# A change to a kernel

A Trainium2 kernel in raw Bass. Each change is traced through the code before it is run; then its result is given, and at the end why.

## The inputs

From the reference program:

~~~python
D_MODEL = 1024
BATCH = 1
SEQ = 512
DEPTH = 2
GRID_W = 64
CTX_LEN = 256
CONV_DIM = 512
CONV_K = 31
ML_HEADS = 4
ML_HEAD_DIM = 128
ML_DIM = ML_HEADS * ML_HEAD_DIM
ML_CHUNK = 128
MLA_HEADS = 8
QK_NOPE = 64
QK_ROPE = 32
V_HEAD = 64
Q_LORA = 768
KV_LORA = 256
ROPE_THETA = 10000.0
ROPE_FREQ = QK_ROPE // 4
MLA_SCALE = (QK_NOPE + QK_ROPE) ** -0.5
Q_BLOCK = 128
D_FF = 4 * D_MODEL
N_BRANCH = 3
LN_EPS = 1e-5
COLS = (2 * CONV_DIM, 3 * ML_DIM, ML_DIM, 4 * ML_HEADS, Q_LORA, KV_LORA, QK_ROPE, N_BRANCH * D_MODEL)
IN_SPLITS = tuple(int(s) for s in np.cumsum(COLS)[:-1])
N_IN = int(sum(COLS))
OFF_GIF = COLS[0] + COLS[1] + COLS[2]
DEPTH_2 = 1
PLE_DIM = 256
D_MIX = D_MODEL
W_GRP = D_MIX // 4
N_HEADS_GRP = 4
HEAD_DIM = W_GRP // N_HEADS_GRP
GMLP_CHUNK = 128
RGLRU_CONV = 4
RGLRU_C = 8.0
HGRN_CHUNK = 64
POOL_WINDOWS = (2, 4, 8, 16)
D_FF_2 = 2816
FFN_CONV = 3
EPS = 1e-6
COLS_A = 2 * W_GRP
COLS_B = 2 * W_GRP
COLS_C = 4 * W_GRP
COLS_D = W_GRP
OFF_B = COLS_A
def setup_inputs(seed=0):
    out = dict(first_inputs(seed))
    for name, value in second_inputs(seed + 1).items():
        if name != "x":
            out[name + "_2"] = value
    return out
def setup_inputs(seed=0):
    import zlib
    import numpy as np
    out = dict(_drawn_inputs(seed))
    spreads = {}
    factors = {'ctx': 6.951,
     'c_ctx': 6.052,
     'b_mod': 5.621,
     'b_dw': 8.0,
     'conv_norm_g': 8.0,
     'conv_norm_b': 8.0,
     'mlstm_norm_g': 8.0,
     'q_norm_g': 8.0,
     'w_uq': 8.0,
     'kv_norm_g': 8.0,
     'w_ukv': 3.712,
     'w_mla_out': 3.668,
     'b_out': 8.0,
     'b1': 8.0,
     'b2': 8.0,
     'norm1_g_2': 3.866,
     'a_ln_g_2': 128.163,
     'a_ln_b_2': 125.559,
     'b_ba_2': 154.335,
     'b_bx_2': 58.915,
     'c_norm_g_2': 86.627,
     'norm2_g_2': 13.272,
     'ffn_conv_b_2': 13.236,
     'norm3_g_2': 200.0,
     'final_g_2': 24.188,
     'a_bs_2': 17.13,
     'b_conv_b_2': 20.849,
     'd_scale_2': 13.355,
     'p_2': 8.0,
     'w_pe_2': 8.0,
     'w_pg_2': 8.0}
    for name, (base, spread) in spreads.items():
        noise = np.random.default_rng([zlib.crc32(name.encode()), seed]).standard_normal(out[name].shape)
        drawn = base * np.exp(spread * noise) if base else spread * noise
        out[name] = jnp.asarray(drawn.astype(out[name].dtype))
    for name, factor in factors.items():
        out[name] = (out[name] * factor).astype(out[name].dtype)
    return out
~~~

## The kernel

This version passes the check below. Parts that the changes do not touch are left out, as marked.

~~~python
from contextlib import ExitStack
import numpy as np
import concourse.bass as bass
from concourse import mybir
F32 = mybir.dt.float32
F32R = mybir.dt.float32r
I32 = mybir.dt.int32
ALU = mybir.AluOpType
ACT = mybir.ActivationFunctionType
AX = mybir.AxisListType
P = 128
D = 1024
KT = D // P
TX, TC = 512, 256
T = TX + TC
NTX, NT = TX // P, T // P
DEPTH = 2
ALPHA = (2 * DEPTH) ** 0.25
# ... lines 19 to 22 left out
MLA_HEADS, NOPE, ROPE, VH = 8, 64, 32, 64
PAIRS = MLA_HEADS // 2
QH = NOPE + ROPE
# ... lines 26 to 36 left out
MOD_FIRST = 16
# ... lines 38 to 45 left out
        self.sem, self.before = sem, 0
    def at(self, k):
        return self.before + k
# ... lines 49 to 59 left out
def parts(width):
    return [(a, min(a + 512, width)) for a in range(0, width, 512)]
# ... lines 62 to 64 left out
    ident = np.eye(P, dtype=np.float32)
# ... lines 66 to 78 left out
        axis, half, k = d // (2 * f), d // f % 2, d % f
# ... lines 80 to 132 left out
        for name, src, at in tile:
# ... lines 134 to 152 left out
def plan_weights(core, a):
    runs, core.runs = [], {}
    def add(name, groups, loads, body=4, split=True, looped=True, kts=None):
        before = runs[-1] if runs else None
        run = Run(name, before.first + before.groups if runs else 0, groups, loads, body,
                  [split] * body if isinstance(split, bool) else split,
                  before.split_first + before.split_total if runs else 0,
                  looped and groups // body >= 3 and split in (True, False), kts)
        runs.append(run)
        core.runs[name] = run
# ... lines 163 to 175 left out
    for l in range(DEPTH):
# ... lines 177 to 187 left out
        def heads(slot, i, q, l=l, uq=tiled(a["w_uq"][l]), ukv=tiled(a["w_ukv"][l])):
# ... lines 189 to 196 left out
            heads_in, lo, size = (4, NOPE, ROPE) if kind == "rope" else (2, 0, NOPE)
# ... lines 198 to 220 left out
    core.run_list = runs
    core.n_groups = runs[-1].first + runs[-1].groups
def load_weights(core, sp, upto):
    for run in core.run_list:
        lo, hi = max(core.loaded, run.first) - run.first, min(upto, run.first + run.groups) - run.first
# ... lines 226 to 251 left out
    core.loaded = max(core.loaded, min(upto, core.n_groups))
# ... lines 253 to 266 left out
    at = order.index(q) - LEAD
    if isinstance(i, int) and i == 0 and at < 0:
        split = [r.first + g for r in core.run_list for g in range(r.groups) if r.split[g % r.body]]
        at = split.index(run.first + q) - LEAD
# ... lines 271 to 303 left out
def bodies(eng, n, before=0):
# ... lines 305 to 312 left out
    at = order.index(q) + LEAD
# ... lines 314 to 323 left out
def bank(core, b, width):
    return core.ps[:, b * 512:b * 512 + width]
def gemm(core, f, width=T):
    return bank(core, 2 * f, width)
def product(core, pe, run, i, q, use, f, high, low, kts=KT, width=T, first=True, last=True, m=P, ready=None, cuts=None, between=None, late=0, ks=None, done=True):
# ... lines 329 to 337 left out
    def with_high(k):
        if ready is not None:
            ready(k)
        for a, b, at in cuts:
            to = out[:, at:at + b - a]
# ... lines 343 to 345 left out
        for a, b, at in cuts:
# ... lines 347 to 355 left out
        mm = with_low(k)
    for k in later:
        with_high(k)
        mm = with_low(k)
    if done:
        mm.then_inc((core.weights_used if done is True else done).sem, 1)
def paired_products(core, pe, run, q, use, f, high, low, ready, width=T, cuts=None, between=None):
# ... lines 363 to 367 left out
    def with_high(g, k):
        for a, b, at in cuts:
            to = outs[g][:, at:at + b - a]
# ... lines 371 to 373 left out
        for a, b, at in cuts:
# ... lines 375 to 384 left out
        mm = with_low(0, k)
# ... lines 386 to 391 left out
        if between is not None and k in between:
# ... lines 393 to 395 left out
        mm = with_low(1, k)
# ... lines 397 to 431 left out
        mm = part(0, 0, k, low, last=(k == KT - 1))
# ... lines 433 to 436 left out
        mm = part(1, 1, k, high, last=(k == behind - 1))
# ... lines 438 to 447 left out
def view(core, at, n, width=T):
# ... lines 449 to 459 left out
F_KTOK, F_MLA = 6144, 9216
# ... lines 461 to 468 left out
def col(core, name, k=0, n=1):
# ... lines 470 to 472 left out
        self.core, self.source = core, a["first_modulation"]
# ... lines 474 to 476 left out
        self.sums = bank(core, 7, 4 * KT)
        self.rows = core.arena[:, 9472:9472 + KT * P].rearrange("p (n c) -> p n c", c=P)
# ... lines 479 to 481 left out
        self.made, self.copied, self.turned, self.ready = (core.flag("first_mod_" + n) for n in (
            "rows_made", "rows_copied", "rows_turned", "ready"))
# ... lines 484 to 520 left out
    core.tokens_in = [core.flag(f"tokens_loaded{k}") for k in range(KT)]
    core.constants_in, core.vectors_in, cond_in = (core.flag(n + "_loaded") for n in ("constants", "vectors", "conditions"))
    core.cleared, cond_ready = core.flag("rows_cleared"), core.flag("conditions_ready")
# ... lines 524 to 579 left out
        mm = pe.matmul(sums[:, 4 * pair:4 * pair + 4], rows(pair), core.cond_pick, start=True, stop=True)
    return mm
def mod_finish(core, dve, l, lo, hi, sums):
    added, mod = core.flag("mod_added"), core.mod[l]
# ... lines 584 to 587 left out
    for at in (8, 32):
# ... lines 589 to 595 left out
        self.core, self.high, self.low = core, high, low
# ... lines 597 to 629 left out
class Modulated(Features):
# ... lines 631 to 636 left out
    def make_high(self, act, tiles=range(KT), free=None):
        for k in tiles:
            if free is not None:
                free(k)
            for j, a, b in self.spans:
                ins = act.activation(self.high[:, k, a:b], self.core.x[:, k, a:b], ACT.Identity, scale=self.scale(k, j),
                                     bias=self.shift(k, j))
            ins.then_inc(self.high_made.sem, 1)
            if k in self.act_tiles:
                self.wait(act, k - 2)
                for j, a, b in self.spans:
                    ins = act.activation(self.tmp[:, k % 2, a:b], self.core.x[:, k, a:b], ACT.Identity, scale=self.scale(k, j),
                                         bias=self.shift(k, j))
                ins.then_inc(self.made_by_act.sem, 1)
    def make_low(self, dve, tiles=range(KT), free=None):
        for k in range(tiles[0], tiles[-1] + 2):
            if k in tiles and k not in self.act_tiles:
                if k >= 2:
                    self.wait(dve, k - 2)
                for j, a, b in self.spans:
                    ins = dve.tensor_scalar(self.tmp[:, k % 2, a:b], self.core.x[:, k, a:b], self.scale(k, j),
# ... lines 658 to 661 left out
    def make_low_in_turn(self, dve, k):
        if k >= 2:
            self.wait(dve, k - 2)
        for j, a, b in self.spans:
            ins = dve.tensor_scalar(self.tmp[:, k % 2, a:b], self.core.x[:, k, a:b], self.scale(k, j), self.shift(k, j), ALU.mult,
# ... lines 667 to 694 left out
        mm = pe.matmul(out[:, a:b], core.ones[rows, :], partial[rows, a:b], start=True, stop=True)
# ... lines 696 to 702 left out
        self.rd, self.both = [slice(0, 4), slice(32, 36)], slice(0, 36)
GATES = T + 272
def project_stage(core, l, seam=None):
    nc, both = core.nc, l == 0
# ... lines 707 to 716 left out
    gates, rows = Gates(core), view(core, A_VA, 4)
# ... lines 718 to 733 left out
        core.u.modulate(l, 0, 1, T, tmp, act_tiles=())
# ... lines 735 to 738 left out
    width = {"conv": wx, "o": wx, "cq": wx, "ckv": T, "small": T}
# ... lines 740 to 929 left out
    def _(dve):
# ... lines 931 to 970 left out
        def gate_rows():
# ... lines 972 to 1009 left out
            args = lambda ins: ins.then_inc(args_ready.sem, 2)
# ... lines 1011 to 1070 left out
class SquareSum:
    def __init__(self, core, dve, tmp):
        self.nc, self.dve, self.tmp, self.total, self.step = core.nc, dve, tmp, core.square_sum, core.flag("square_step")
        self.nc.vector.memset(self.total, 0.0).then_inc(self.step.sem, 1)
    def add(self, x, n, before=0):
        self.dve.wait_ge(self.step.sem, self.step.at(2 * n + 1) + 2 * before)
        self.nc.vector.tensor_tensor(self.tmp, x, x, ALU.mult).then_inc(self.step.sem, 1)
        self.dve.wait_ge(self.step.sem, self.step.at(2 * n + 2) + 2 * before)
        self.nc.vector.tensor_tensor(self.total, self.total, self.tmp, ALU.add).then_inc(self.step.sem, 1)
class TokenScale:
    def __init__(self, core, rstd, half, squares, count=D, name="token"):
        self.core, self.rstd, self.half, self.squares, self.count = core, rstd, half, squares, count
        self.summed, self.logged, self.step = (core.flag(f"{name}_{n}") for n in ("summed", "logged", "step"))
    def sum(self, pe):
        total = self.core.flag("square_step")
        pe.wait_ge(total.sem, total.at(0))
        pe.matmul(self.squares, self.core.ones, self.core.square_sum, start=True, stop=True).then_inc(self.summed.sem, 1)
# ... lines 1088 to 1106 left out
def attention_stage(core, l):
    nc, both = core.nc, l == 0
# ... lines 1109 to 1111 left out
    kr_and_one, one_row = core.ranks[NOPE:QH + 1, R_GIF:R_GIF + T], core.ranks[QH:QH + 1, R_GIF:R_GIF + T]
    keys_of = [core.free[:, h * T:(h + 1) * T] for h in range(MLA_HEADS)]
    queries = [core.free[:, at:at + PAIRS * T].rearrange("p (f t) -> p f t", t=T) for at in (F_MLA, 8 * T)]
    out = queries[0]
    values = core.ranks[:, 0:NT * MLA_HEADS * VH].rearrange("p (n h e) -> p n h e", n=NT, e=VH)
    at = NT * MLA_HEADS * VH
    probs = [core.ranks[:, at + n * TX:at + (n + 1) * TX] for n in range(4)]
    sums = [core.ranks[:, at + (4 + j) * TX:at + (5 + j) * TX] for j in range(2)]
    ctx_sums = [core.rope[:, j * TC:(j + 1) * TC] for j in range(2)]
    round_keys, round_queries = ([tile[:, j, 0:T] for j in range(2)] for tile in (core.ring_high, core.ring_low))
    raw, mixed = [keys_of[4 + r] for r in range(2)], [keys_of[6 + r] for r in range(2)]
    rot = core.conv[NOPE:QH, SPARE:SPARE + TX]
    mod_rows = core.conv[:, SPARE + TX:SPARE + TX + P]
# ... lines 1125 to 1140 stand in the diff
    conv_total, conv_norm = gemm(core, 3, wz), {n: core.flag("at_conv_" + n) for n in (
        "spread_summed", "copied", "totals_ready", "centered", "squared", "logged", "step", "scaled")}
    c = conv_norm
    steps = ["kr", "perm0", "perm1", "k0", "k1", "k2", "k3"] + [f"v{t}" for t in range(NT - 1)]
    last_use = {"qr0": ("rope", 0), "qr1": ("rope", 1), f"v{NT - 1}": ("kv", 1)} | {f"qn{p}": ("nope", p) for p in range(PAIRS)}
# ... lines 1146 to 1152 stand in the diff
    def projected(eng, name):
        if name in last_use:
            eng.wait_ge(core.weights_used.sem, group_done(core, run, *at_group(*last_use[name])))
        else:
            eng.wait_ge(s["projected"].sem, s["projected"].at(steps.index(name) + 1))
    items = NT + 1 if both else NT
    steps_of = [(p, i) for p in range(PAIRS) for i in range(items)]
    units = [(j, r) for j in range(2) for r in range(NTX)] + ([(j, NTX) for j in range(2)] if both else [])
    units_of = {1: (0, 1), 2: (2, None), 3: (3, 4), 4: (5, None), 5: (6, 7), 6: (8, 9)} if both else {i: (2 * i - 2, 2 * i - 1) for i in range(1, 5)}
    row_sets, closings = (2, 2) if both else (1, 1)
# ... lines 1163 to 1176 stand in the diff
    def _(sp):
        prefetch(core, sp, f"heads{l}")
    @block.tensor
    def _(pe):
        def weights(kind, n):
            return core.ring[:, landed(core, pe, run, *at_group(kind, n)), :]
        def queries_of(kind, n, name):
            w = weights(kind, n)[:, 0:6 * P].rearrange("p (k c) -> p k c", c=P)
            for a, b in parts(wq):
# ... lines 1186 to 1188 left out
        def turn_mods(b):
            pe.wait_ge(mod_copied.sem, mod_copied.at(b + 1))
# ... lines 1191 to 1202 left out
        def conv_totals(n):
            pe.wait_ge(c["copied"].sem, c["copied"].at(n))
# ... lines 1205 to 1227 left out
        def unit(p, u):
            j, r = units[u]
            n = p * len(units) + u
# ... lines 1231 to 1239 stand in the diff
                                   start=True, stop=True, skip_group_check=True)
            else:
                for c in range(NT - NTX):
                    mm = pe.matmul(rough[:, c * TC:(c + 1) * TC], round_queries[j][0:QH, TX + c * P:TX + (c + 1) * P],
                                   round_keys[j][0:QH, TX:T], start=True, stop=True, skip_group_check=True)
            mm.then_inc(s["rough_scored"].sem, 1)
        def turn_rows(p, ctx):
# ... lines 1247 to 1253 stand in the diff
            if p:
                pe.wait_ge(s["even_copied"].sem, s["even_copied"].at(p + 3))
                pe.wait_ge(s["odd_copied"].sem, s["odd_copied"].at(p + 3))
            else:
                pe.wait_ge(c["step"].sem, c["step"].at(2))
            for a, b in parts(T):
# ... lines 1260 to 1290 left out
        def score(g, j):
            p, i = steps_of[g]
            if g:
                pe.wait_ge(s["exp_ready"].sem, s["exp_ready"].at(2 * g - 1 + j))
# ... lines 1295 to 1297 left out
            copied = s["odd_rows_copied" if j else "rows_copied"]
            if i == 0:
                pe.wait_ge(copied.sem, copied.at(row_sets * p + 1))
                if j == 0:
                    pe.wait_ge(s["kr_copied"].sem, s["kr_copied"].at(2 * p + 2))
            if i < NT:
                mm = pe.matmul(scores[j], keys_of[2 * p + j][0:QH + 1, i * P:(i + 1) * P], queries[j][0:QH + 1, p, 0:TX],
                               start=True, stop=True)
            else:
                pe.wait_ge(copied.sem, copied.at(row_sets * p + 2))
                for x in range(NT - NTX):
                    mm = pe.matmul(scores[j][:, x * TC:(x + 1) * TC], keys_of[2 * p + j][0:QH + 1, TX + x * P:TX + (x + 1) * P],
                                   queries[j][0:QH + 1, p, TX:T], start=True, stop=True, skip_group_check=True)
            mm.then_inc(s["scored"].sem, 1)
        def total(p, ctx):
# ... lines 1313 to 1318 stand in the diff
                source, to = (ctx_sums[j], last_totals if last_ctx else totals[:, 0:TC]) if ctx else (sums[j], totals)
                mm = pe.matmul(to[j * VH:(j + 1) * VH, :], core.ones[:, 0:VH], source, start=True, stop=True, skip_group_check=True)
            mm.then_inc(s["totaled"].sem, 1)
        def attend(g):
            p, i = steps_of[g]
            n = p * closings
            pe.wait_ge(s["exp_ready"].sem, s["exp_ready"].at(2 * g + 2))
            if g == 0:
                pe.wait_ge(s["v_copied"].sem, s["v_copied"].at(3))
# ... lines 1328 to 1351 stand in the diff
                if g == 1:
                    pe.wait_ge(s["v_copied_by_act"].sem, s["v_copied_by_act"].at(3))
                unit(p + 1, first)
            score(g, 1)
            if g:
# ... lines 1357 to 1372 stand in the diff
    def _(act):
        def raw_queries(r):
            projected(act, f"qr{r}")
            act.activation(raw[r][:, 0:wq], spot(f"qr{r}")[:, 0:wq], ACT.Copy, scale=MLA_SCALE).then_inc(s["raw_copied"].sem, 1)
        def exponent(g, j):
            p, i = steps_of[g]
            act.wait_ge(s["scored"].sem, s["scored"].at(2 * g + j + 1))
            if g >= 2:
                act.wait_ge(s["attended"].sem, s["attended"].at(g - 1))
                before, at = steps_of[g - 2]
                act.wait_ge(s["added"].sem, s["added"].at(adds_until(before, at, j)))
            act.activation(probs[(2 * g + j) % 4], scores[j], ACT.Exp).then_inc(s["exp_ready"].sem, 1)
        def rounded_queries(p, j):
            act.activation(round_queries[j][0:QH, 0:wq], queries[j][0:QH, p, 0:wq], ACT.Copy).then_inc(s["rounded"].sem, 1)
        def rounded_keys(p, j):
            act.wait_ge(s["kr_copied"].sem, s["kr_copied"].at(2 * p + j + 1))
            act.activation(round_keys[j][0:QH, :], keys_of[2 * p + j][0:QH, :], ACT.Copy).then_inc(s["rounded"].sem, 1)
        def rounded(p, j):
            act.wait_ge(s["rough_scored"].sem, s["rough_scored"].at(p * len(units)))
            rounded_queries(p, j)
            rounded_keys(p, j)
# ... lines 1394 to 1403 stand in the diff
        def spread_copy(n):
            act.wait_ge(c["spread_summed"].sem, c["spread_summed"].at(n))
            act.activation(partial[:, 0:wz], conv_total, ACT.Copy).then_inc(c["copied"].sem, 1)
# ... lines 1407 to 1412 left out
        for p in range(PAIRS):
            if p == 1:
                spread_copy(2)
            elif p == 2:
# ... lines 1417 to 1433 left out
        for p in range(PAIRS):
# ... lines 1435 to 1439 left out
            act.activation(keys_of[2 * p][0:NOPE, :], spot(f"k{p}")[0:NOPE, :], ACT.Copy).then_inc(s["even_copied"].sem, 1)
# ... lines 1441 to 1445 left out
        for t in range(1, NT, 2):
# ... lines 1447 to 1449 left out
            act.activation(values[:, t].rearrange("p h e -> p (h e)"), v_bank(t), ACT.Copy).then_inc(s["v_copied_by_act"].sem, 1)
# ... lines 1451 to 1462 left out
    def _(pool):
# ... lines 1464 to 1466 left out
        nc.gpsimd.memset(small_max, 0.0).then_inc(s["one_ready"].sem, 1)
        pool.wait_ge(s["one_ready"].sem, s["one_ready"].at(2))
        pool.wait_ge(c["scaled"].sem, c["scaled"].at(4))
        for h in range(MLA_HEADS):
            if h == 4:
# ... lines 1472 to 1481 stand in the diff
            step = s["rope_step"]
            projected(dve, f"perm{r}")
# ... lines 1484 to 1486 left out
            for i in range(4):
                h, rows = 4 * r + i, slice(i * ROPE, (i + 1) * ROPE)
                dst = queries[h % 2][NOPE:QH, h // 2, :]
                if both:
                    nc.vector.tensor_copy(dst[:, TX:T], raw[r][rows, TX:T])
                ins = nc.vector.tensor_tensor(dst[:, 0:TX], raw[r][rows, 0:TX], mixed[r][rows, 0:TX], ALU.add)
            ins.then_inc(s["q_rotated"].sem, 1)
        def odd_queries(p):
            projected(dve, f"qn{p}")
            nc.vector.tensor_scalar(queries[1][0:NOPE, p, 0:wq], spot(f"qn{p}")[NOPE:P, 0:wq], MLA_SCALE, None, ALU.mult)\
                .then_inc(s["odd_copied"].sem, 1)
        def maximum(p, u):
            j, r = units[u]
# ... lines 1500 to 1532 stand in the diff
        def invert(p, ctx, which):
            dve.wait_ge(s["totals_copied"].sem, s["totals_copied"].at(closings * p + ctx + 1))
            a, b = halves[which]
            part = (recip_ctx if ctx else recip)[:, a:b]
            nc.vector.reciprocal(part, part).then_inc(s["inverted"].sem, 1)
        def invert_last(ctx, which):
            p = PAIRS - 1
            dve.wait_ge(s["totaled"].sem, s["totaled"].at(closings * p + ctx + 1))
            if which == 0:
                dve.wait_ge(s["divided"].sem, s["divided"].at(closings * p))
            a, b = halves[which]
            to, source = (recip_ctx, last_totals) if ctx else (recip, totals)
            nc.vector.reciprocal(to[:, a:b], source[:, a:b]).then_inc(s["inverted"].sem, 1)
# ... lines 1546 to 1552 stand in the diff
            nc.vector.tensor_copy(mod_rows, mod_in).then_inc(mod_copied.sem, 1)
        step = s["kr_step"]
        dve.wait_ge(core.flag("conv_step").sem, core.flag("conv_step").at(0))
        dve.wait_ge(core.rope_loaded.sem, core.rope_loaded.at(16))
        projected(dve, "kr")
        nc.vector.tensor_tensor(rot, spot("kr")[NOPE:QH, 0:TX], sin[NOPE:QH], ALU.mult).then_inc(step.sem, 1)
        nc.vector.tensor_tensor(kr[:, 0:TX], kr[:, 0:TX], cos[NOPE:QH], ALU.mult).then_inc(step.sem, 1)
# ... lines 1560 to 1589 left out
        for t in range(0, NT, 2):
            projected(dve, f"v{t}")
            nc.vector.tensor_copy(values[:, t].rearrange("p h e -> p (h e)"), v_bank(t)).then_inc(s["v_copied"].sem, 1)
            for u in range(t + 5, min(t + 7, len(units))):
                maximum(0, u)
        row_copy(0, 0)
        for g, (p, i) in enumerate(steps_of):
            if i == items - 1 and p + 1 < PAIRS:
                row_copy(p + 1, 0)
# ... lines 1599 to 1611 stand in the diff
                copy_mods(mod_steps.index(g))
            if i == 0 and both:
                row_copy(p, 1)
            for ctx, which in (inverse_at if p + 1 < PAIRS else inverse_at_last).get(i, []) if p else []:
                invert(p - 1, ctx, which)
# ... lines 1617 to 1641 left out
def mlstm_stage(core, l, hidden):
    nc, both = core.nc, l == 0
# ... lines 1644 to 1651 left out
    at = R_CQ
# ... lines 1653 to 1663 left out
    at = R_GIF - 2 * 532
# ... lines 1665 to 1669 left out
    ident, late = core.picks[:, 0, :], core.picks[:, 1, :]
# ... lines 1671 to 1702 left out
    def moments(dve, chunks_done):
        for c in chunks_done:
            if last_out[c] in by_dve:
                dve.wait_ge(s["last_added"].sem, s["last_added"].at(4 * by_dve.index(last_out[c]) + 4))
# ... lines 1707 to 1795 left out
                mm.then_inc(s["attended"].sem, 1)
# ... lines 1797 to 1813 left out
                act.wait_ge(s["attended"].sem, s["attended"].at(k - 1))
# ... lines 1815 to 1834 left out
    def _(pool):
# ... lines 1836 to 1845 left out
        def divide(n):
            d, c, _ = steps[n]
            k, added = out_no[n], s["out_added"]
            pool.wait_ge(s["den_step"].sem, s["den_step"].at(3 * (k + 1)))
            values, recip = num[k % 2][:, :, 0:P], den[k % 2][:, 8:12].unsqueeze(2).to_broadcast([P, 4, P])
            if fresh[n]:
                nc.gpsimd.tensor_tensor(hs[:, c], values, recip, ALU.mult).then_inc(added.sem, 1)
            else:
                nc.gpsimd.tensor_tensor(values, values, recip, ALU.mult).then_inc(added.sem, 1)
                pool.wait_ge(added.sem, added.at(pool_steps[n] - 1))
                nc.gpsimd.tensor_tensor(hs[:, c], hs[:, c], values, ALU.add).then_inc(added.sem, 1)
# ... lines 1857 to 1871 left out
    def _(dve):
        for i, source in enumerate((core.ident, core.late)):
# ... lines 1874 to 1878 left out
        def probs(n):
# ... lines 1880 to 1893 left out
            dve.wait_ge(s["attended"].sem, s["attended"].at(k + 1))
# ... lines 1895 to 1924 left out
    core.head_norm = HeadNorm(core, l, s, hs, mean_var, shift, sigo, mla, mla_out, ntk, len(outs), n_steps, pool_steps[outs[-1]],
                              heads_of_act, lambda dve: moments(dve, stat_late), lambda dve: denominator(dve, n_steps - 1), divide_late)
class LateModulation:
    def __init__(self, core, l, a, heads_out):
        self.core, self.l, self.n = core, l, 2 if l == 0 else 1
# ... lines 1930 to 1948 left out
        for j, source in enumerate(self.sources):
# ... lines 1950 to 1996 left out
        self.core, self.l, self.s, self.hs, self.mean_var, self.shift, self.sigo = core, l, s, hs, mean_var, shift, sigo
# ... lines 1998 to 2000 left out
        self.copied = core.flag("ml_attention_copied")
# ... lines 2002 to 2012 left out
            act.wait_ge(s["attended"].sem, s["attended"].at(self.n_outs))
# ... lines 2014 to 2082 left out
    nc, both = core.nc, l == 0
# ... lines 2084 to 2238 left out
def scale_residual(core, act, l, g, bias, spans, after=None):
    ready = core.flag("gated_bias_ready")
    act.wait_ge(ready.sem, ready.at(1))
    for k in range(KT):
        if after is not None:
            after(k)
        for j, (a, b) in enumerate(spans):
            ins = act.activation(core.x[:, k, a:b], core.x[:, k, a:b], ACT.Identity, scale=ALPHA, bias=core.gated_bias[:, k, j:j + 1])
# ... lines 2247 to 2252 left out
def add_total(core, dve, k, w, x_ready, before=0):
# ... lines 2254 to 2261 left out
class Seam:
    def __init__(self, core, l, following, ranges, tiles, cols, gains, spans, first_gain, first_bias):
        self.core, self.nc, self.l, self.following, self.ranges = core, core.nc, l, following, ranges
        self.y, self.square_total, self.total = tiles[0:2], tiles[2], tiles[3]
        self.width, self.split = ranges[-1][1], len(ranges) == 2
# ... lines 2267 to 2287 left out
        at = 5 * 512 + TC if j == 2 else 7 * 512 + 8 * j
# ... lines 2289 to 2351 left out
    def add_tile(self, dve, k, a, b, late):
        v, x = self.nc.vector, self.core.x
        total, squares, y = self.total[:, a:b], self.square_total[:, a:b], self.y[k % 2][:, a:b]
# ... lines 2355 to 2357 left out
            v.tensor_tensor(total, total if k > 1 else x[:, 0, a:b], x[:, k, a:b], ALU.add).then_inc(self.s["total"].sem, 1)
# ... lines 2359 to 2378 left out
        at = 1 + 8 * h
# ... lines 2380 to 2487 left out
    def finish(self, act, k):
        for h, (a, b) in enumerate(self.ranges):
# ... lines 2490 to 2492 left out
            ins = act.activation(x, x, ACT.Identity, scale=col(self.core, f"ln2_g{self.l}", k), bias=col(self.core, f"ln2_b{self.l}", k))
# ... lines 2494 to 2504 left out
        self.core, self.nc = core, core.nc
# ... lines 2506 to 2542 left out
class TokenSquares:
    def __init__(self, core, seam, rstd, cols):
        self.core, self.nc, self.seam, self.rstd = core, core.nc, seam, rstd
        self.mean, self.half, self.first, self.exact = (cols[:, 4 * n:4 * n + 4] for n in range(4))
        self.sums, self.wide = seam.col_sum(2, 0, NTX), bank(core, 7, TX)
# ... lines 2548 to 2558 left out
    def add(self, dve):
        total = self.seam.square_total
        for k in range(1, KT):
            self.wait(dve, "squared", k + 1)
            if k > 1:
                self.wait(dve, "added", k - 1)
            self.nc.vector.tensor_tensor(total, total, self.seam.y[k % 2], ALU.add).then_inc(self.s["added"].sem, 1)
# ... lines 2566 to 2602 left out
def out_mlp_stage(core, l, seam):
    nc, both = core.nc, l == 0
# ... lines 2605 to 2618 left out
    total, square_total, shift, mean, rstd, half = core.total, *(tile(n) for n in range(9, 14))
# ... lines 2620 to 2627 left out
        result = [lambda f, a=a, b=b: gemm(core, f)[:, a:b] for a, b in spans]
# ... lines 2629 to 2632 left out
        result = [lambda f: bank(core, 2 * f, 1024).rearrange("p (g e) -> p g e", e=512)[:, :, 0:256]]
    extra = lambda f: bank(core, 2 * f, 1024)[:, T:T + 2 * ns]
    if not both:
        core.gate_rates = GateRates(core)
    use = lambda i, q: 4 + 8 * i + q // 2
    evictions = lambda k: free[k % 2].at(k // 2 + 2)
    added = lambda q: free[q % 2].at(4 + 8 * (quarters - 1) + 4 + q // 2 + 2)
# ... lines 2640 to 2710 left out
        for n, source in enumerate((gain, bias)):
# ... lines 2712 to 2798 left out
        for n, source in enumerate((gain, bias)):
# ... lines 2800 to 2953 left out
    core.mix = s_view(core, S_MIX, 8)
    levels = core.arena[:, S_CONST:S_CONST + 8 * P].bitcast(I32)
    core.levels = levels.rearrange("p (l t) -> p l t", t=P)
    core.pool_inv = s_view(core, S_CONST + 8 * P, 2)
    at = [S_SCRATCH]
# ... lines 2959 to 3880 left out
def build(nc, a, out, cols):
    core = Core()
    core.nc = nc
    with ExitStack() as ctx:
        def sb(name, shape):
            return ctx.enter_context(nc.sbuf_tensor(name, shape, F32))
# ... lines 3887 to 3904 left out
        def space(stack, name, n, side="left"):
            return stack.enter_context(nc.sbuf_tensor(name, [P, n], F32, side=side))[:, :]
        def features(stack, name, n, width, kind=Features, side="left"):
            return kind(core, *(stack.enter_context(nc.sbuf_tensor(f"{name}_{part}", [P, n, width], F32R, side=side))[:, :, :]
# ... lines 3909 to 3930 left out
        with ExitStack() as layers:
# ... lines 3932 to 3942 left out
            for l in range(DEPTH):
                w, late = (T, TX) if l == 0 else (TX, TX)
                with ExitStack() as branches:
                    core.conv = space(branches, f"conv{l}", ARENA - A_CONV)
                    with ExitStack() as outer:
# ... lines 3948 to 3958 left out
                        core.picks = outer.enter_context(nc.sbuf_tensor(f"triangles{l}", [P, 2, P], F32R))[:, :, :]
# ... lines 3960 to 4011 left out
~~~

## The check

Each version is built for the chip and then run in the instruction-level simulator with its race detector on. The run must end, and the outputs must be finite and agree with the reference within bounds. A version can fail by a data race, a semaphore race, a deadlock, NaN or inf, wrong values, a read of memory that it has not written, or a refusal by the build. The simulator fills memory that was never written with NaN and refuses most reads of bytes that still belong to an earlier tile.

## Change 1, to the kernel above

~~~diff
--- before.py
+++ after.py
@@ -1125,16 +1125,16 @@
     recip = core.conv[:, SPARE:SPARE + TX]
     recip_ctx = core.rope[:, 2 * TC:3 * TC]
     small_max = core.conv[:, SPARE + TX + P:SPARE + TX + P + 40]
-    row_gap, last_totals = 32, bank(core, 6, TC)
+    row_gap, last_totals = 32, bank(core, 2, TC)
     cos, sin, perm = core.rope[:, 0:TX], core.rope[:, TX:2 * TX], core.rope[:, 2 * TX:2 * TX + P]
     s = {n: core.flag("at_" + n) for n in (
         "projected", "kr_step", "kr_rotated", "one_ready", "kr_copied", "raw_copied", "rope_step", "q_rotated", "even_copied", "odd_copied",
         "v_copied", "v_copied_by_act", "rounded", "rough_scored", "max_ready", "rows_turned", "rows_copied", "odd_rows_copied", "scored", "exp_ready",
         "added", "attended", "totaled", "result_copied", "totals_copied", "inverted", "divided")}
-    rough, scores, result, totals = gemm(core, 0), [bank(core, 2 + j, TX) for j in range(2)], bank(core, 4, TX), bank(core, 5, TX)
-    ctx_result, rows, mod_bank = core.ps[:, TX + TC:2 * TX], bank(core, 6, TX), bank(core, 7, 512)
+    roughs, scores, result, totals = [gemm(core, n) for n in range(2)], [bank(core, 6 + j, TX) for j in range(2)], bank(core, 4, TX), bank(core, 5, TX)
+    ctx_results, rows = [bank(core, 4 if p + 1 < PAIRS else 0, TC) for p in range(PAIRS)], [bank(core, 3, TX), bank(core, 2, TX)]
     n_mods = len(MOD_HEAD[l])
-    mod_in, mod_sums = mod_bank[:, 0:P], mod_bank[:, 512 - 2 * MOD_FIRST:]
+    mod_in, mod_sums = totals[:, 0:P], bank(core, 1, 512)[:, 512 - 2 * MOD_FIRST:]
     mod_copied, mod_turned = core.flag("modulation_rows_copied"), core.flag("modulation_turned")
     z, wz = conv_view(core), wq
     squares, partial, mean, half = keys_of[0:4], keys_of[0], keys_of[0], keys_of[1]
@@ -1146,7 +1146,7 @@
     place = {"kr": 2, "qr0": 0, "qr1": 1, "qn0": 2, "perm0": 0, "perm1": 1, "qn1": 0, "qn2": 1, "qn3": 2, "k0": 3, "k1": 2, "k2": 3,
              "k3": 2}
     spot = lambda name: gemm(core, place[name])
-    v_bank = lambda t: bank(core, (2, 3, 4, 5, 7, 1)[t], 512)
+    v_bank = lambda t: bank(core, (6, 7, 4, 5, 2, 1)[t], 512)
     def at_group(kind, n):
         g = HEAD_GROUPS[l].index((kind, n))
         return g // 4, g % 4
@@ -1163,14 +1163,18 @@
     adds_of_pair = 2 * (items - 1)
     def unit_at(p, i, j):
         return units_of.get(i, (None, None))[j] if p + 1 < PAIRS else None
+    def rough_at(p, u):
+        return roughs[u % 2 if p else 0]
     def adds_until(p, i, j):
         return p * adds_of_pair + 2 * (max(i, 1) - 1) + j + 1
     mod_steps = [g for g, (p, i) in enumerate(steps_of) if both and i in (2, 4)]
     n_steps = len(mod_steps)
     assert 2 * n_steps == n_mods
     halves = [(0, TC), (TC, TX)]
-    inverse_at = {0: [(0, 0)], 2: [(0, 1)], 4: [(1, 0)]} if both else {0: [(0, 0)], 5: [(0, 1)]}
-    inverse_at_last = {0: [(0, 0)], 1: [(0, 1)], 2: [(1, 0)]} if both else {0: [(0, 0)], 1: [(0, 1)]}
+    inverse_at = {0: [(0, 0)], 2: [(0, 1)], 4: [(1, 0)]} if both else {1: [(0, 0)], 3: [(0, 1)]}
+    inverse_at_last = {0: [(0, 0)], 1: [(0, 1)], 2: [(1, 0)]} if both else {1: [(0, 0)], 2: [(0, 1)]}
+    divide_at = (3, 5) if both else (4,)
+    last_of = lambda p, ctx: p * items + (NT if ctx else NT - 1)
     inverses = 3 if both else 2
     block = core.block
     @block.sync
@@ -1231,9 +1235,11 @@
             if r in (0, NTX):
                 pe.wait_ge(s["rounded"].sem, s["rounded"].at(4 * p + (2 * j + 2 if p else j + 3)))
             if n:
-                pe.wait_ge(s["max_ready"].sem, s["max_ready"].at(n))
-            if both and p >= 2 and u == 0:
-                pe.wait_ge(s["result_copied"].sem, s["result_copied"].at(2 * (p - 1)))
+                pe.wait_ge(s["max_ready"].sem, s["max_ready"].at(n - 1 if p and u else n))
+            if both and p and u == 1:
+                for copied in (s["rows_copied"], s["odd_rows_copied"]):
+                    pe.wait_ge(copied.sem, copied.at(row_sets * p))
+            rough = rough_at(p, u)
             if r < NTX:
                 for a, b in parts(T):
                     mm = pe.matmul(rough[:, a:b], round_queries[j][0:QH, r * P:(r + 1) * P], round_keys[j][0:QH, a:b],
@@ -1247,7 +1253,7 @@
             pe.wait_ge(s["max_ready"].sem, s["max_ready"].at((p + 1) * len(units) if ctx else p * len(units) + 2 * NTX))
             for r in range(NTX, NT) if ctx else range(NTX):
                 at = (r - NTX if ctx else r) * P
-                mm = pe.matmul(rows[ctx * 64:ctx * 64 + row_gap + 1, at:at + P], small_max[:, r:r + row_gap + 1], core.ident,
+                mm = pe.matmul(rows[ctx][ctx * 64:ctx * 64 + row_gap + 1, at:at + P], small_max[:, r:r + row_gap + 1], core.ident,
                                start=True, stop=True, skip_group_check=True)
             mm.then_inc(s["rows_turned"].sem, 1)
         def project_keys(p, between):
@@ -1313,6 +1319,8 @@
             n = p * closings + ctx
             pe.wait_ge(s["added"].sem, s["added"].at(adds_until(p, NT if ctx else NT - 1, 1)))
             last_ctx = ctx and p + 1 == PAIRS
+            if both and not ctx:
+                pe.wait_ge(mod_copied.sem, mod_copied.at(2 * p + 2))
             if n and not last_ctx:
                 pe.wait_ge(s["totals_copied"].sem, s["totals_copied"].at(n))
             for j in range(2):
@@ -1328,24 +1336,24 @@
                 pe.wait_ge(s["v_copied_by_act"].sem, s["v_copied_by_act"].at(3))
             if i < NT:
                 if i == 0 and p:
-                    pe.wait_ge(s["result_copied"].sem, s["result_copied"].at(n - 1 if both else n))
+                    pe.wait_ge(s["result_copied"].sem, s["result_copied"].at(n))
                 for j in range(2):
                     mm = pe.matmul(result[j * VH:(j + 1) * VH, :], values[:, i, 2 * p + j, :], probs[(2 * g + j) % 4],
                                    start=(i == 0), stop=(i == NT - 1), skip_group_check=True)
             else:
-                if p:
-                    pe.wait_ge(s["result_copied"].sem, s["result_copied"].at(n))
+                if p + 1 < PAIRS:
+                    pe.wait_ge(s["result_copied"].sem, s["result_copied"].at(n + 1))
                 for x in range(NT - NTX):
                     for j in range(2):
-                        mm = pe.matmul(ctx_result[j * VH:(j + 1) * VH, :], values[:, NTX + x, 2 * p + j, :],
+                        mm = pe.matmul(ctx_results[p][j * VH:(j + 1) * VH, :], values[:, NTX + x, 2 * p + j, :],
                                        probs[(2 * g + j) % 4][:, x * TC:(x + 1) * TC], start=(x == 0), stop=(x == NT - NTX - 1),
                                        skip_group_check=True)
             mm.then_inc(s["attended"].sem, 1)
-            if i >= NT - 1:
-                total(p, i == NT)
         for g, (p, i) in enumerate(steps_of):
             first, second = unit_at(p, i, 0), unit_at(p, i, 1)
             score(g, 0)
+            if p and i == 1 and not both:
+                total(p - 1, 0)
             if i == items - 1 and p + 1 < PAIRS:
                 turn_rows(p + 1, 0)
             if first is not None:
@@ -1357,16 +1365,25 @@
                 attend(g - 1)
             if second is not None:
                 unit(p + 1, second)
+            if both and i == NT:
+                total(p, 0)
+            elif both and i == 0 and p:
+                total(p - 1, 1)
             if g in mod_steps:
                 b = mod_steps.index(g)
                 if b:
+                    if p + 1 < PAIRS:
+                        pe.wait_ge(s["max_ready"].sem, s["max_ready"].at((p + 1) * len(units) + (3 if i == 2 else 5)))
                     turn_mods(b - 1)
                 else:
                     pe.wait_ge(s["v_copied"].sem, s["v_copied"].at(3))
+                if p:
+                    pe.wait_ge(s["totals_copied"].sem, s["totals_copied"].at(closings * p))
                 mod_rows_pair(core, pe, run, *at_group("mod", 2 * b), mod_in)
             if i == 0 and both:
                 turn_rows(p, 1)
         attend(len(steps_of) - 1)
+        total(PAIRS - 1, closings - 1)
         if both:
             turn_mods(n_steps - 1).then_inc(mod_turned.sem, 1)
     @block.scalar
@@ -1394,10 +1411,11 @@
         def row_copy(p, ctx):
             act.wait_ge(s["rows_turned"].sem, s["rows_turned"].at(row_sets * p + ctx + 1))
             n, lo = (TC, TX) if ctx else (TX, 0)
-            act.activation(queries[0][QH:QH + 1, p, lo:lo + n], rows[ctx * 64:ctx * 64 + 1, 0:n], ACT.Copy).then_inc(s["rows_copied"].sem, 1)
+            act.activation(queries[0][QH:QH + 1, p, lo:lo + n], rows[ctx][ctx * 64:ctx * 64 + 1, 0:n], ACT.Copy).then_inc(s["rows_copied"].sem, 1)
         def close_attended(p):
+            act.wait_ge(s["attended"].sem, s["attended"].at(last_of(p, 0) + 1))
+            act.activation(out[:, p, 0:TX], result, ACT.Copy).then_inc(s["result_copied"].sem, 1)
             act.wait_ge(s["totaled"].sem, s["totaled"].at(2 * p + 1))
-            act.activation(out[:, p, 0:TX], result, ACT.Copy).then_inc(s["result_copied"].sem, 1)
             if p:
                 act.wait_ge(s["divided"].sem, s["divided"].at(2 * p))
             act.activation(recip, totals, ACT.Copy).then_inc(s["totals_copied"].sem, 1)
@@ -1472,10 +1490,30 @@
                 pool.wait_ge(s["q_rotated"].sem, s["q_rotated"].at(2))
             nc.gpsimd.tensor_copy(keys_of[h][NOPE:QH + 1, :], kr_and_one).then_inc(s["kr_copied"].sem, 1)
         pool.wait_ge(s["kr_copied"].sem, s["kr_copied"].at(MLA_HEADS))
-        for p in range(PAIRS - 1):
-            for ctx, (source, a, b) in enumerate(((recip, 0, TX), (recip_ctx, TX, T))[0:closings]):
-                pool.wait_ge(s["inverted"].sem, s["inverted"].at(inverses * p + 2 + ctx))
-                nc.gpsimd.tensor_tensor(out[:, p, a:b], out[:, p, a:b], source, ALU.mult).then_inc(s["divided"].sem, 1)
+        def add(g, j):
+            p, i = steps_of[g]
+            here = probs[(2 * g + j) % 4]
+            pool.wait_ge(s["exp_ready"].sem, s["exp_ready"].at(2 * g + j + 1))
+            if i == NT:
+                ins = nc.gpsimd.tensor_tensor(ctx_sums[j], here[:, 0:TC], here[:, TC:2 * TC], ALU.add)
+            elif i == 1:
+                if p and j == 0:
+                    pool.wait_ge(s["totaled"].sem, s["totaled"].at(closings * p))
+                ins = nc.gpsimd.tensor_tensor(sums[j], probs[(2 * g - 2 + j) % 4], here, ALU.add)
+            else:
+                pool.wait_ge(s["added"].sem, s["added"].at(adds_until(p, i - 1, j)))
+                ins = nc.gpsimd.tensor_tensor(sums[j], sums[j], here, ALU.add)
+            ins.then_inc(s["added"].sem, 1)
+        def divide(p, ctx):
+            source, a, b = ((recip, 0, TX), (recip_ctx, TX, T))[ctx]
+            pool.wait_ge(s["inverted"].sem, s["inverted"].at(inverses * p + 2 + ctx))
+            nc.gpsimd.tensor_tensor(out[:, p, a:b], out[:, p, a:b], source, ALU.mult).then_inc(s["divided"].sem, 1)
+        for g, (p, i) in enumerate(steps_of):
+            if i:
+                add(g, 0)
+                add(g, 1)
+            if p and i in divide_at:
+                divide(p - 1, divide_at.index(i))
     @block.vector
     def _(dve):
         def rotate_queries(r):
@@ -1500,33 +1538,24 @@
             dve.wait_ge(s["rough_scored"].sem, s["rough_scored"].at(p * len(units) + u + 1))
             if u == 0 and p == 0:
                 dve.wait_ge(s["one_ready"].sem, s["one_ready"].at(2))
-            at = row_gap * j + r
+            at, rough = row_gap * j + r, rough_at(p, u)
             if r < NTX:
                 to, source = small_max[:, at:at + 1], rough
             else:
                 to, source = small_max[:, at:at + NT - NTX], rough[:, 0:2 * TC].rearrange("p (n t) -> p n t", t=TC)
             nc.vector.tensor_reduce(to, source, AX.X, ALU.max, negate=True).then_inc(s["max_ready"].sem, 1)
-        def add(g, j):
-            p, i = steps_of[g]
-            here = probs[(2 * g + j) % 4]
-            dve.wait_ge(s["exp_ready"].sem, s["exp_ready"].at(2 * g + j + 1))
-            if i == NT:
-                ins = nc.vector.tensor_tensor(ctx_sums[j], here[:, 0:TC], here[:, TC:2 * TC], ALU.add)
-            elif i == 1:
-                ins = nc.vector.tensor_tensor(sums[j], probs[(2 * g - 2 + j) % 4], here, ALU.add)
-            else:
-                dve.wait_ge(s["added"].sem, s["added"].at(adds_until(p, i - 1, j)))
-                ins = nc.vector.tensor_tensor(sums[j], sums[j], here, ALU.add)
-            ins.then_inc(s["added"].sem, 1)
         def row_copy(p, ctx):
             dve.wait_ge(s["rows_turned"].sem, s["rows_turned"].at(row_sets * p + ctx + 1))
             n, lo = (TC, TX) if ctx else (TX, 0)
-            nc.vector.tensor_copy(queries[1][QH:QH + 1, p, lo:lo + n], rows[ctx * 64 + 32:ctx * 64 + 33, 0:n])                .then_inc(s["odd_rows_copied"].sem, 1)
+            nc.vector.tensor_copy(queries[1][QH:QH + 1, p, lo:lo + n], rows[ctx][ctx * 64 + 32:ctx * 64 + 33, 0:n]).then_inc(s["odd_rows_copied"].sem, 1)
         def close_attended(p):
+            width, lo, source = (TC, TX, ctx_results[p]) if both else (TX, 0, result)
+            dve.wait_ge(s["attended"].sem, s["attended"].at(last_of(p, closings - 1) + 1))
+            nc.vector.tensor_copy(out[:, p, lo:lo + width], source).then_inc(s["result_copied"].sem, 1)
+        def close_totals(p):
             n = closings * p + closings
-            to, width, lo, source = (recip_ctx, TC, TX, ctx_result) if both else (recip, TX, 0, result)
+            to, width = (recip_ctx, TC) if both else (recip, TX)
             dve.wait_ge(s["totaled"].sem, s["totaled"].at(n))
-            nc.vector.tensor_copy(out[:, p, lo:lo + width], source).then_inc(s["result_copied"].sem, 1)
             if p:
                 dve.wait_ge(s["divided"].sem, s["divided"].at(n - closings))
             nc.vector.tensor_copy(to, totals[:, 0:width]).then_inc(s["totals_copied"].sem, 1)
@@ -1546,7 +1575,7 @@
         def divide_last(ctx):
             p = PAIRS - 1
             dve.wait_ge(s["inverted"].sem, s["inverted"].at(inverses * p + 2 + ctx))
-            by, width, lo, source = (recip_ctx, TC, TX, ctx_result) if ctx else (recip, TX, 0, result)
+            by, width, lo, source = (recip_ctx, TC, TX, ctx_results[p]) if ctx else (recip, TX, 0, result)
             nc.vector.tensor_tensor(out[:, p, lo:lo + width], source, by, ALU.mult).then_inc(s["divided"].sem, 1)
         def copy_mods(b):
             dve.wait_ge(core.weights_used.sem, group_done(core, run, *at_group("mod", 2 * b + 1)))
@@ -1599,13 +1628,14 @@
             first, second = unit_at(p, i, 0), unit_at(p, i, 1)
             if first is not None:
                 maximum(p + 1, first)
-            if i:
-                add(g, 0)
-                add(g, 1)
+            if i == 1 and p and not both:
+                close_totals(p - 1)
             if second is not None:
                 maximum(p + 1, second)
             if i == 0 and p:
                 close_attended(p - 1)
+                if both:
+                    close_totals(p - 1)
             if both and g + 1 == len(steps_of):
                 invert_last(0, 0)
             if g in mod_steps:
~~~

### Trace

1. Hunks in order.
   - `last_totals` moves to bank 2. `roughs` covers banks 0-1 and 2-3, `scores` banks 6 and 7, and `rows` becomes [bank 3, bank 2]. `ctx_results` is bank 4 (bank 0 for pair 3), `mod_in` is `totals[:, 0:P]` in bank 5, and `mod_sums` is columns 480-511 of bank 1.
   - `v_bank` becomes (6,7,4,5,2,1).
   - New `rough_at`, `divide_at`, `last_of`; layer-1 inversion steps move.
   - `unit` waits `max_ready` one lower and adds row waits.
   - `turn_rows` and `row_copy` index `rows[ctx]`.
   - `total` gains a `mod_copied` wait and leaves `attend`; the waits in `attend` change.
   - Mod steps gain `max_ready` and `totals_copied` waits.
   - Act `close_attended` waits on `attended` first.
   - `add` moves from Vector to Pool; `divide` interleaves with it.
   - Vector `close_attended` splits off `close_totals`.

2. Rough double buffer. For p≥1, unit n writes the buffer last used by unit n-2, and `max_ready.at(n - 1)` counts maxima 0..n-2. At u=0 the wait is n, which also covers the change from the single buffer of pair 0. With `both`, unit 9 uses columns 0-511 of `roughs[1]`, so bank 2 only. The parity holds in both layers.

3. Could `rows` collide with `roughs[1]`?
   - `turn_rows(p+1,0)` into bank 3 waits `(p+1)*10+8`, so unit 7 has been read. Unit 9 then touches only bank 2.
   - `turn_rows(p,1)` into bank 2 waits all ten maxima.
   - The next pair's unit 1 spans banks 2-3 and waits `row_sets * p`, for example 4 copies before pair 2: exactly pairs 0 and 1.
   - In layer 1 that wait is absent, but `score(g,j)` at i=0 waited `copied.at(p + 1)` for both j, and unit 1 follows at i=1.

4. v4 now sits in bank 2.
   - Layer 0: `turn_rows(0,1)` waits `max_ready` 10. The Vector loop issues v4's copy at t=4 and then `maximum(0,9)`. The Trainium skill calls that queue strict FIFO, so the read precedes maximum 9's increment.
   - Layer 1: there are only 8 units, t=4 adds no maximum, and `max_ready` 8 says nothing about v4. Is `unit(1,1)` early? At g=1, `attend(0)` runs before `second`, and its `v_copied.at(3)` includes v4. That line orders it.

5. v0 and v1 move to banks 6 and 7, where k2 lies (`place` 3). The value projections and their waits are left out, as are the g=0 score lines. Whether k2's copies are awaited before v0 cannot be read here. `project_keys(3)` shows only `at(6)`, which covers k1, so this remains a risk rather than a finding.

6. Mod buffers.
   - `mod_rows_pair` writes bank 5 after `totals_copied.at(2p)`. The first use follows v3's copy, through `v_copied_by_act.at(3)` at g=1.
   - `total(p,0)` waits `mod_copied.at(2p+2)`. Pair 0 has b=0,1, so 2; pair 3 has b=6,7, so 8.
   - `turn_mods` writes bank 1 while Vector may read a rough. At i=2 the wait +3 covers units 0-2; at i=4 the wait +5 covers units 0-4, and the outstanding unit 5 is in banks 2-3. Pair 3 has no outstanding units.
   - A rough fills only columns 0-255 of bank 1, so the data in 480-511 survives. `start=True` clears bits, not data, and the visible mod matmul starts and stops by itself.

7. Result in bank 4, with `both`. `attend(p,5)` finishes; Act waits `7p+6` and copies, giving `result_copied` 2p+1. `attend(p,6)` waits that value and writes the same bank. Vector waits `7p+7` and copies, giving 2p+2. `attend(p+1,0)` waits 2(p+1). Each increment is ordered behind the preceding one, so the shared semaphore has no ambiguous wait. Pair 3 uses bank 0, idle after maximum 39, so `result` survives for `divide_last`.

8. Totals. With `both`, `total(p,0)` runs at (p,6), needing Pool additions through i=5: 12p+10. Act waits `totaled` 2p+1 only after its result copy. PE reaches that total after units 8 and 9 and needs no exponent of (p,6), so even an early Act position makes no cycle. `total(p,1)` runs at (p+1,0), needing 12p+12 additions and `totals_copied` 2p+1. In layer 1, `total(p-1,0)` at (p,1) needs 10p additions, all of pair p-1.

9. Pool additions.
   - The removed Vector block carried waits on `exp_ready` and on the prior `added`; both are kept.
   - Overwriting `sums` at i=1 waits `totaled.at(closings * p)`: 2 for pair 1 in layer 0, 1 in layer 1. In layer 1 that total is issued after `score(g,0)` at i=1 and needs pair p-1's additions and, for p≥2, `totals_copied` p-1 from `close_totals(p-2)` in the preceding pair, so there is no circle. `ctx_sums` at i=6 is behind the same wait.
   - Operands are `probs`, `sums` and `ctx_sums`, all SBUF, legal for GpSimd; the same partitions are read and written, so no core reads another's output.

10. Does `divide` block Pool for ever?
    - Layer 0: divide(p-1,0) at i=3 needs inversion 3(p-1)+2, issued at i=2 (for pair 3 at i=1); the ctx division at i=5 needs +3, issued at i=4 (for pair 3 at i=2).
    - Layer 1: inversions at 1 and 3, division at 4; for pair 3 inversions at 1 and 2.
    - Exponent g needs additions of g-2, at i=5 that of i=3, which Pool issues before the division. Vector's inversion depends on maxima, mod copies and totals of earlier steps only.
    - Vector's `close_totals(p-1)` waits the division of p-2, done in the preceding pair.

11. Tail. `total(3,0)` waits `totals_copied` 6 and `mod_copied` 8. `total(3,1)` uses bank 2, whose rows were awaited by `score(3,6)` through `copied.at(8)`. `invert_last` waits `totaled` 7 or 8 and `divided` 6, which Pool reaches at (3,5). In layer 1, `total(3,0)` waits `totals_copied` 3, from `close_totals(2)`. The final `turn_mods` writes bank 1, apart from bank 0, which `divide_last` reads. The reader of `mod_sums` is left out.

12. Weighing. The riskiest printed accesses are the layer-1 reuse of bank 2, closed by `v_copied.at(3)` in `attend(0)`, and the bank 4 context result, closed by `result_copied.at(n + 1)`. No printed line yields a race or a cycle. The main doubt is the unseen ordering of v0/v1 behind k2 in banks 6-7, which would be a data race if missing. The forecast is a pass.

Verdict before the run: it passes the check (chance of passing: 68 in 100).

### Result

The version passed the check. It also gave the right result on a Trainium2 chip.

## Why change 1 passed

A near version failed with a data race:

~~~text
PsumBankConflict: PSUM bank conflict (core 0): DVE READ(ps) and the earlier PE WRITE(ps) both use PSUM bank 1, partitions 0-31, and nothing orders them: the earlier instruction is PE instruction #1938 and engine DVE is only synchronized with PE instructions through #1934.
Prior Instruction I-3268 :  PE Matmult wait:S[at_max_ready_75]>=10 out=[dt.float32@ps_set+768:[[4096, 128], [1, 256]]] in=[dt.float32r@weights_high_set:[[2048, 96], [1, 256]], dt.float32r@weights_low_set+128:[[2048, 96], [1, 128]]] start_tensor_calc=True stop_tensor_calc=True tile_size=(128, 128) tile_position=(0, 0) 
[cut]
~~~

From that version to this one (the hunks that bear on the fault; 6 others are left out):

~~~diff
--- before.py
+++ after.py
@@ -1132,10 +1132,8 @@
         "v_copied", "v_copied_by_act", "rounded", "rough_scored", "max_ready", "rows_turned", "rows_copied", "odd_rows_copied", "scored", "exp_ready",
         "added", "attended", "totaled", "result_copied", "totals_copied", "inverted", "divided")}
-    roughs = [core.ps[:, n * T:(n + 1) * T] for n in range(2)]
-    scores, result, totals = [bank(core, n, TX) for n in (3, 6)], bank(core, 4, TX), bank(core, 5, TX)
-    rows, mod_bank = [bank(core, n, TX) for n in (2, 0)], bank(core, 7, 512)
-    ctx_result = mod_bank[:, P:P + TC]
+    roughs, scores, result, totals = [gemm(core, n) for n in range(2)], [bank(core, 6 + j, TX) for j in range(2)], bank(core, 4, TX), bank(core, 5, TX)
+    ctx_results, rows = [bank(core, 4 if p + 1 < PAIRS else 0, TC) for p in range(PAIRS)], [bank(core, 3, TX), bank(core, 2, TX)]
     n_mods = len(MOD_HEAD[l])
-    mod_in, mod_sums = mod_bank[:, 0:P], mod_bank[:, 512 - 2 * MOD_FIRST:]
+    mod_in, mod_sums = totals[:, 0:P], bank(core, 1, 512)[:, 512 - 2 * MOD_FIRST:]
     mod_copied, mod_turned = core.flag("modulation_rows_copied"), core.flag("modulation_turned")
     z, wz = conv_view(core), wq
@@ -1239,10 +1237,10 @@
             if n:
                 pe.wait_ge(s["max_ready"].sem, s["max_ready"].at(n - 1 if p and u else n))
-            if both and p and u in (0, 2 * NTX + 1):
+            if both and p and u == 1:
                 for copied in (s["rows_copied"], s["odd_rows_copied"]):
-                    pe.wait_ge(copied.sem, copied.at(row_sets * p if u == 0 else row_sets * p + 1))
+                    pe.wait_ge(copied.sem, copied.at(row_sets * p))
             rough = rough_at(p, u)
             if r < NTX:
-                for a, b in ((0, TC), (TC, T)) if p and u % 2 else parts(T):
+                for a, b in parts(T):
                     mm = pe.matmul(rough[:, a:b], round_queries[j][0:QH, r * P:(r + 1) * P], round_keys[j][0:QH, a:b],
                                    start=True, stop=True, skip_group_check=True)
~~~

The riskiest place is the relaxed wait `s["max_ready"].at(n - 1 if p and u else n)`: PE may write one rough while Vector still reduces the other. That is safe only if the two roughs share no PSUM bank.

The near version had the same wait, but `core.ps[:, n * T:(n + 1) * T]` put the roughs at columns 0-767 and 768-1535. Both touched bank 1, at columns 512-767 and 768-1023.

The message shows I-3268 writing `ps_set+768` for 256 columns after `at_max_ready_75]>=10`. That fits unit 11 (pair 1, u=1). The Vector read is not named; likely it is the `maximum` of unit 10, over columns 0-767. The columns are disjoint but the bank is the same. The message decides the failure: nothing orders the two accesses. The Trainium skill's PSUM page states the same rule: guard by bank and quadrant, not by address.

Here `gemm(core, n)` starts the roughs at banks 0 and 2, so 768 columns fill banks 0-1 and 2-3. The outstanding maximum reads only banks that the next unit does not write. Rows share banks 2-3 with `roughs[1]`; with `both`, `copied.at(row_sets * p)` at u=1 orders that reuse. The result reports a pass in the simulator and on the chip; no chip run of the near version is shown.

The trace in hindsight. Steps 1 to 3 decided it: banks 0-1 against 2-3, the buffer last used by unit n-2, and the row waits. They never asked outright whether the outstanding maximum shares a bank with the next unit, which is what broke the near version, and step 12 ranked two other accesses as riskiest.

Step 10 is false in "maxima, mod copies and totals of earlier steps only": Vector's queue also passes `row_copy` waiting on `rows_turned`, `close_attended` waiting on `attended`, and `close_totals` waiting on `divided`, which the step's next sentence does name. The conclusion of no cycle stands.

Step 2 is too wide in "unit n writes the buffer last used by unit n-2": pair 0 uses only `roughs[0]`, so at pair 1, u=1, `roughs[1]` is written as a rough for the first time. There the row waits and `v_copied.at(3)` of steps 3 and 4 order the reuse of banks 2-3, not a maximum.

Step 5 rested on left-out lines; the pass settles its v0/v1 doubt for this version. Step 8 did not see where Act's close is issued.

To carry over. When a double-buffered PSUM tile lets PE write one half while Vector reads the other, compute the first and last bank of each half: disjoint columns within one bank still conflict.
